# A change to a kernel

A Trainium2 kernel in raw Bass. Each change is traced through the code before it is run; then its result is given, and at the end why.

## The inputs

From the reference program:

~~~python
D_MODEL = 1024
BATCH = 1
SEQ = 512
DEPTH = 2
HEAD_DIM = 64
ROPE_DIMS = HEAD_DIM // 4
ROPE_THETA = 500000.0
Q_BLOCK = 128
CONV_W = 3
CONV_WIDTH = 512
DIFF_HEADS = 4
DIFF_V_DIM = 2 * HEAD_DIM
NSA_HEADS = 8
NSA_GROUPS = 2
NSA_HPG = NSA_HEADS // NSA_GROUPS
CMP_BLOCK = 32
CMP_STRIDE = 16
SEL_BLOCK = 64
SEL_TOPK = 16
N_LOCAL_SEL = 2
WINDOW = 512
PHI_HIDDEN = 128
BRANCH_WIDTH = 512
N_BRANCHES = 3
D_FF = 2816
ALPHA = (2 * DEPTH) ** 0.25
BETA = (8 * DEPTH) ** -0.25
LN_EPS = 1e-5
NEG = -1e30
BIG = 1e30
COL_SIZES = (CONV_WIDTH, CONV_WIDTH, CONV_WIDTH,
             DIFF_HEADS * 2 * HEAD_DIM, DIFF_HEADS * 2 * HEAD_DIM, DIFF_HEADS * DIFF_V_DIM,
             NSA_HEADS * HEAD_DIM, 6 * NSA_GROUPS * HEAD_DIM, N_BRANCHES * NSA_HEADS,
             N_BRANCHES * D_MODEL)
D_IN = sum(COL_SIZES)
SPLIT_POINTS = tuple(int(c) for c in np.cumsum(COL_SIZES)[:-1])
N_MIXERS = 2
N_A_LAYERS = (DEPTH + 1) // 2
N_B_LAYERS = DEPTH // 2
RMS_EPS = 1e-6
def setup_inputs(seed=0):
    out = dict(first_inputs(seed))
    for name, value in second_inputs(seed + 1).items():
        if name != "x":
            out[name + "_2"] = value
    return out
def setup_inputs(seed=0):
    import zlib
    import numpy as np
    out = dict(_drawn_inputs(seed))
    spreads = {}
    factors = {'diff_lambda': 2.957,
     'diff_subln': 6.569,
     'ffn_conv_b': 3.234,
     'a_gate_b_2': 8.0,
     'b_w1_2': 8.0,
     'b_w2_2': 8.0,
     'b_a0_2': 3.055,
     'b_a1_2': 3.023,
     'b_a2_2': 3.154,
     'b_gn_b_2': 8.0,
     'nsa_cmp_pos': 4.416,
     'a_conv_b_2': 3.256,
     'a_b_out_2': 3.48}
    for name, (base, spread) in spreads.items():
        noise = np.random.default_rng([zlib.crc32(name.encode()), seed]).standard_normal(out[name].shape)
        drawn = base * np.exp(spread * noise) if base else spread * noise
        out[name] = __import__('jax').numpy.asarray(drawn.astype(out[name].dtype))
    for name, factor in factors.items():
        out[name] = (out[name] * factor).astype(out[name].dtype)
    return out
~~~

## The kernel

This version passes the check below. Parts that the changes do not touch are left out, as marked.

~~~python
import concourse.bass as bass
from concourse import mybir
from concourse.alu_op_type import AluOpType as ALU
from contextlib import ExitStack
import math
import numpy as np
F32 = mybir.dt.float32
F32R = mybir.dt.float32r
ACT = mybir.ActivationFunctionType
AXX = mybir.AxisListType.X
P = 128
S = 512
D = 1024
KT = D // P
# ... lines 15 to 45 left out
VSG_N = 2 * P + 3 * NH
PCOL = {}
_at = 0
for _name, _n in (("conv_a", 12), ("subln", 1), ("ln1_g", 8), ("ln1_b", 8), ("ln2_g", 8), ("ln2_b", 8),
                  ("up_w", 2 * FT * 3), ("up_b", 2 * FT), ("pos", 2 * CMP_BLOCK), ("phi_w2k", P), ("phi_w2v", HD),
                  ("lam", 4 * HD), ("lam_init", 1), ("lam_keep", 1)):
    PCOL[_name] = (_at, _n)
    _at += _n
NPAR = _at
CCOL = {}
_at = 0
for _name, _n in (("ident", P), ("rot", P), ("maskneg", P), ("mean", P), ("cmask", ST * NCMP),
                  ("cvalid", ST * NCMP), ("cos", S), ("sin", S), ("eps", 1)):
    CCOL[_name] = (_at, _n)
    _at += _n
NCST = _at
S2 = 256
MH, MT = 4, 2
F2T = 4 * KT
RMS_EPS, GN_EPS = 1e-6, 64e-5
LRU_C = 8.0
K0 = math.exp(-0.5)
RC = S // P
# ... lines 69 to 74 stand in the diff
HALF = F2T // 2
C_HUP, C_HDN = HALF, 2 * KT
B_MFF = C_MQ + C_MK + C_MV + C_MO
C_TAIL = B_MFF + 2 * (C_HUP + C_HDN)
B_LRU = DEPTH * CPL
B_TAIL0 = B_LRU + C_LRU_IN + C_LRU_GATE + C_LRU_OUT
B_RWKV = B_TAIL0 + C_TAIL
B_LORA = B_RWKV + KT
B_V = B_LORA + C_LORA
B_R = B_V + KT
B_RWO = B_R + KT
B_TAIL1 = B_RWO + C_RWO
N_CHUNKS = B_TAIL1 + C_TAIL
SPLIT_RUNS = ((B_LRU, C_LRU_IN), (B_LRU + C_LRU_IN + C_LRU_GATE, C_LRU_OUT + C_TAIL),
              (B_TAIL1 - C_RWO, C_RWO + C_TAIL))
SPL = CPL - C_PHI
def n_split(c):
    if c < CPL:
        return c if c <= B_PHI else c - C_PHI
    return DEPTH * SPL + sum(min(max(c - b, 0), n) for b, n in SPLIT_RUNS)
HI0 = KT
SRC = {n: KT * i for i, n in enumerate(("lru_in", "lru_out", "q0", "o0", "up0", "rwo", "q1", "o1", "up1"))}
NHR = D // HD
# ... lines 98 to 107 left out
for _name, _n in (("mask1", 2 * P), ("mask2", 2 * P), ("upper", SUB), ("lower", SUB), ("reset", S), ("ones", P), ("sel", 2 * NHR - 2)):
# ... lines 109 to 123 left out
def build(nc, a, out, stop=None):
    ctx = ExitStack()
    with ctx:
# ... lines 127 to 131 left out
        def both(name, shape):
            base = -(-nc.sbuf_base // 32) * 32
            whole = sb(name, shape)
            return whole, nc.alloc_sbuf_tensor_at(name + "_r", shape, F32R, offset=base)
        ARENA = 73
        arena_base = -(-nc.sbuf_base // 32) * 32
        sb("arena", [P, ARENA, S])
        def over(name, first, n, dt=F32):
            return nc.alloc_sbuf_tensor_at(name, [P, n, S], dt, offset=arena_base + first * S * 4)[:]
# ... lines 141 to 145 left out
        Z = over("Z", 16, 28)
        PROB, PT = Z[:, 0:8, :], Z[:, 8:12, :]
        Y, YL = over("Y", 44, 12), over("Y_lo", 44, 12, F32R)
        SCR = Y[:, 4:12, :]
# ... lines 150 to 152 left out
        def tiles(*parts):
            return [t[:, i, :] for t in parts for i in range(t.shape[1])]
        SWAP = over("SWAP", 68, 2)
        NB = NG * NCMP
        BLK = SCR[:, 0:4, :].rearrange("p t s -> p (t s)")[:, 0:2 * 2 * 8 * NB].rearrange("p (a h e b) -> p a h e b", a=2, h=2, e=8)
        HB = SCR[0:NB, 6, 0:2 * P].rearrange("p (a h) -> p a h", a=2)
        YH = tiles(over("Y_hi_a", 28, 4, F32R), over("Y_hi", 16, 8, F32R))
        YLs = tiles(over("Y_lo_a", 44, 4, F32R), over("Y_lo_b", 24, 4, F32R), over("Y_lo_c", 36, 4, F32R))
        RS = sb("RS", [P, S])
        G0 = tiles(over("G0_a", 68, 5), over("G0_b", 53, 3))
        GATES = G0 + tiles(over("G1_a", 64, 4), over("G1_b", 32, 4), over("G2_a", 48, 4), over("G2_b", 40, 2), over("G2_c", 52, 1)) + [RS[:]]
        M, ML = G0, tiles(over("M_lo_a", 68, 5, F32R), over("M_lo_b", 53, 3, F32R))
        MR = tiles(over("M_hi", 56, KT, F32R))
        T1 = over("T1", 60, KT)
        FH, FL, FHR = over("F", 16, FT), over("F_lo", 16, FT, F32R), over("F_hi", 16 + FT, FT, F32R)
        FHRF = FHR.bitcast(F32)
        T = over("T", 8, KT)
        N, NL = over("N", 56, KT), over("N_lo", 56, KT, F32R)
        ZL2 = over("Z_lo", 16, 28, F32R)
        HW, HL = over("H", 16, HALF), over("H_lo", 16, HALF, F32R)
        HR = over("H_hi", 16 + HALF, HALF, F32R)
        HRF = HR.bitcast(F32)
        PART = over("PART", 48, KT)
# ... lines 176 to 182 stand in the diff
        H = sb("PHI", [P, 2, NG, NCMP])
        KCC = sb("KCC", [P, 32])
        VCC = sb("VCC", [32, NG, HD])
        CS = sb("CS", [P, ST, NH, NCMP])
        CM = sb("CM", [P, 4, ST * NH])
        AM = sb("AM", [P, 2, 4, 4])
        LAM = sb("LAM", [P, 2 * HD + 8])
        MS = sb("MS", [P, 2, ST * DH])
        LE = sb("LE", [P, 2, 2, 2, P + 2])
        def cst(name):
            c, n = CCOL[name]
            return CST[:, c:c + n]
        def par(name, i=0, n=None):
            c, m = PCOL[name]
            return PAR[:, c + i:c + (m if n is None else i + n)]
        landed = [sem(f"landed{j}") for j in range(RING)]
        used = sem("used")
        x_in = [sem(f"x_in{h}") for h in range(2)]
        cst_in = sem("cst_in")
        par_in = sem("par_in")
        x_ready = sem("x_ready")
        out_done = sem("out_done")
        zc = sem("zc")
# ... lines 206 to 248 left out
        LRU = sb("LRU", [P, 4, KT])
        MID = sb("MID", [P, 3, KT, RC])
        YC_ADD = LE[:].rearrange("p a b c t -> p (a b c t)")[:, 0:HPG * HD]
        MN = MEMT.rearrange("p t n -> p (t n)").rearrange("p (k s) -> p k s", k=KT)
        CST2 = CST2T.rearrange("p t n -> p (t n)")
        MK = Z[:, 8:12, :].rearrange("p k s -> p (k s)").rearrange("p (k s) -> p k s", k=KT)
        MV = Z[:, 12:16, :].rearrange("p k s -> p (k s)").rearrange("p (k n) -> p k n", k=2)
        MNH, MNL = [t.rearrange("p t n -> p (t n)").rearrange("p (k s) -> p k s", k=KT) for t in (MEM_HI, MEM_LO)]
        MNHF = MNH.bitcast(F32)
        MP = T[:, 0:4, :].rearrange("p k s -> p (k s)").rearrange("p (u h s) -> p u h s", u=2, h=MH)
        SPARE = RHF[:].rearrange("p j (e s) -> p (j e) s", e=2)
        VSGF = VSG[:].rearrange("p t n -> p (t n)")
        CSF = CS[:].rearrange("p t h n -> p (t h n)")
        cos0 = CCOL["cos"][0]
        MIX = [[T[:, n, :] for n in range(KT)], [SPARE[:, n, :] for n in range(KT)]]
        TW, TA_, TG = Y[0:HD, 8, :], Y[HD:P, 8, :], Y[:, 10, :]
        AR = over("AR", 8, 2 * KT).rearrange("p (a n) s -> p a n s", a=2)
        BH, KH, VH = Y[:, 0:KT, :], Z[:, 8:16, :], Z[:, 16:24, :]
        G2W = CST[:, cos0:cos0 + D]
        LEF = LE[:].rearrange("p a b c t -> p (a b c t)")
        STAGE = Y[:, 11, :].rearrange("p (i c h t) -> p i c h t", i=2, c=RC, h=2)
        SOLVE = Z[:, 24:28, :].rearrange("p k s -> p (k s)").rearrange("p (i s t) -> p i s t", i=2, s=SUB)
        DIAG = [t.rearrange("p (h t) -> p h t", h=NHR) for t in (VSGF[:, 0:S], VSGF[:, S:2 * S], LEF[:, 0:S], LEF[:, S:2 * S])]
# ... lines 272 to 278 stand in the diff
        LANES = []
        for L in range(2):
            g1 = SPARE[:, 0:2, :] if L == 0 else Z[:, 24:26, :]
            g2 = SPARE[:, 2:4, :] if L == 0 else Z[:, 26:28, :]
            xt, bktok = (SPARE[:, 4, :], SPARE[:, 5, :]) if L == 0 else (Y[:, 11, :], over("BKTOK", 72, 1)[:, 0, :])
            LANES.append(dict(
                g1=g1.rearrange("p k s -> p (k s)").rearrange("p (q a t) -> p q a t", q=QU, a=2),
                g2=g2.rearrange("p k s -> p (k s)").rearrange("p (q a t) -> p q a t", q=QU, a=2),
                xt=xt.rearrange("p (q t) -> p q t", q=QU), bktok=bktok.rearrange("p (a n c) -> p a n c", a=2, n=2),
                vtok=CSF[:, L * 256:L * 256 + 256].rearrange("p (n c) -> p n c", n=2),
                sh=(CSF[:, 512:768] if L == 0 else CST[:, CCOL["rot"][0]:CCOL["rot"][0] + 2 * P]).rearrange("p (n h i) -> p n h i", n=2, h=2)))
        ROWS = VSGF[0:NHR, 0:S]
        CAST = LE[:].rearrange("p a b c t -> p (a b c t)")[0:NHR, 0:D]
        TMP = [RS[:], over("TMP", 72, 1)[:, 0, :]]
        STATE = PAR[:, 0:KT * HD].rearrange("p (n i) -> p n i", n=KT)
        def par2(name, i=0, n=None):
            c, m = P2COL[name]
            return PAR2[:, c + i:c + (m if n is None else i + n)]
        def cst2(name, i=0, n=None):
            c, m = C2COL[name]
            return CST2[:, c + i:c + (m if n is None else i + n)]
        par2_in = sem("par2_in")
        cst2_in = sem("cst2_in")
# ... lines 302 to 313 left out
        lru_in = sem("lru_in")
        lru_dve = sem("lru_dve")
        LRU_CONV, LRU_Q, LRU_Y = 0, KT, 2 * KT
        lru_gate = sem("lru_gate")
        lru_rate = sem("lru_rate")
        lru_ea = sem("lru_ea")
        lru_m = sem("lru_m")
        scaled = sem("scaled")
        mq = sem("mq")
        mv = sem("mv")
        m_sc, m_max, m_exp, m_p, m_tr, m_pt, m_o = [sem(f"m_{k}") for k in ("sc", "max", "exp", "p", "tr", "pt", "o")]
        src_hi, src_lo = sem("src_hi"), sem("src_lo")
        mem_hi, mem_lo = sem("mem_hi"), sem("mem_lo")
        mup_r = sem("mup_r")
        mup = sem("mup")
        mix = sem("mix")
        rkv = sem("rkv")
        lora = sem("lora")
        lw = sem("lw")
        la = sem("la")
        kk = {k: sem(f"kk_{k}") for k in ("sum", "root", "cast", "done")}
        cum = sem("cum")
        rw = {k: sem(f"rw_{k}") for k in (
# ... lines 337 to 343 stand in the diff
            for j in range(RING):
                sp.dma_start(ring[:, j, :], a["weights"][j]).then_inc(landed[j], 16)
                if j < 2:
                    half = slice(j * KT // 2, (j + 1) * KT // 2)
                    sp.dma_start(X[:, half, :], a["x"][:, half, :]).then_inc(x_in[j], 16)
            sp.dma_start(CST[:], a["cst"]).then_inc(cst_in, 16)
            sp.dma_start(PAR2[:], a["par2"]).then_inc(par2_in, 16)
            with sp.Fori(1, N_CHUNKS // RING) as q:
                for j in range(RING):
                    sp.wait_ge(used, q * RING + (j + 1 - RING))
                    sp.dma_start(ring[:, j, :], a["weights"][bass.ds(q * RING + j, 1)]
                                 .rearrange("a p c -> (a p) c")).then_inc(landed[j], 16)
            for n in range(0, KT, 2):
                sp.wait_ge(xr2, 6 * KT + n + 2)
                sp.dma_start(out[:, n:n + 2, :], X[:, n:n + 2, :]).then_inc(out_done, 16)
            sp.wait_ge(out_done, KT // 2 * 16)
        @block.tensor
        def _(pe):
            mm = nc.tensor.matmul
            def arrived(quad, j):
                pe.wait_ge(landed[j], quad * 16 + 16)
            def three(o, lh, ll, rh, rl, start, stop):
                mm(o, lh, rh, start=start, stop=False)
# ... lines 367 to 815 left out
                ins.then_inc(rw["lora_a"] if n < KT - 1 else used, 1)
            pe.wait_ge(mix, 5 * KT)
            pe.wait_ge(lw, KT)
            pe.wait_ge(la, 3 + KT)
            pe.wait_ge(rw["g2"], 1)
            pe.sem_inc(used, 1)
            pe.wait_ge(kk["root"], 2)
            def kk_cast(n):
                if n >= 2:
                    pe.wait_ge(kk["done"], n - 1)
                head_cast(4 + n % 2, n).then_inc(kk["cast"], 1)
            def diagonal_grams(n):
                pe.wait_ge(rw["hat"], n + 1)
                if n >= 1:
                    pe.wait_ge(rw["ext"], n)
                for c in range(RC):
                    for h in range(2):
                        rows, t = slice(h * HD, h * HD + HD), slice(c * P, c * P + P)
                        ins = mm(ps[:, 6 + h, t], BH[rows, n, t], AR[rows, 1, n, t], start=True, stop=True)
                ins.then_inc(rw["gram"], 1)
            kk_cast(0)
            kk_cast(1)
            for n in range(KT):
# ... lines 839 to 846 stand in the diff
                if n >= 2:
                    pe.wait_ge(rw["bv"], n - 1)
                mm(ps[:, 4 + n % 2, :], cst2("ones"), TMP[n % 2], start=True, stop=True).then_inc(rw["bonus"], 1)
            for n in range(KT):
                c = B_R + n
                if n < RING:
                    pe.wait_ge(rkv, 2 * KT + n + 1)
                else:
                    pe.wait_ge(rw["r"], n - RING + 1)
                arrived(c // RING, c % RING)
# ... lines 857 to 866 stand in the diff
            def unit(u):
                c, n0, L = u // 4, 2 * (u % 4), u % 2
                return LANES[L], 4 * L, n0, slice(c * P, c * P + P), c
            def heads():
                for q in range(QU):
                    yield q, q // 2, slice((q % 2) * HD, (q % 2) * HD + HD)
            def turn_tokens(u):
                B, o, n0, t, c = unit(u)
                if u >= 2:
                    pe.wait_ge(rw["yc"], u - 1)
                pe.wait_ge(rw["r"], n0 + 2)
                for e, src in enumerate((BH, KH)):
                    for n in range(2):
                        ins = nc.tensor.transpose(ps[:, o, (2 * e + n) * P:(2 * e + n) * P + P], src[:, n0 + n, t], cst("ident"))
                ins.then_inc(rw["tr"], 1)
                for n in range(2):
                    ins = nc.tensor.transpose(ps[:, o + 1, n * P:n * P + P], VH[:, n0 + n, t], cst("ident"))
                ins.then_inc(rw["tr"], 1)
                if u >= 2 and c < RC:
                    pe.wait_ge(rw["st"], min(u - 1, 4 * (RC - 1)))
                if u >= 3:
                    pe.wait_ge(rw["out"], u - 2)
                for q, n, rows in heads():
# ... lines 890 to 904 left out
            def blocks_below(u):
                B, o, n0, t, c = unit(u)
                for q in range(QU):
                    ins = mm(ps[:, o + 3, q * HD:q * HD + HD].rearrange("p (b j) -> p b j", b=2), B["g1"][:, q, 1, :],
                             X0[:, q, :].rearrange("p (b j) -> p b j", b=2)[:, :, 0:SUB], start=True, stop=True)
# ... lines 910 to 963 left out
            def outputs(u):
# ... lines 965 to 973 left out
                if c < RC - 1:
# ... lines 975 to 1005 left out
        def _(act):
# ... lines 1007 to 1027 left out
            def layer_norm(l, i, bias, following):
# ... lines 1029 to 1033 left out
                av(RS[:], QSUM, ACT.Sqrt, bias=cst("eps")).then_inc(s["act"], 1)
                for n in range(KT):
                    act.wait_ge(s["y"], at * KT + n + 1)
                    av(XH[:, n, :], X[:, n, :], ACT.Identity, bias=par(bias, n, 1)).then_inc(s["hi"], 1)
# ... lines 1038 to 1054 left out
            for l in range(DEPTH):
# ... lines 1056 to 1099 left out
                def exps(u):
# ... lines 1101 to 1104 left out
                    for m in range(4):
                        ins = av(PROB[:, (u % 2) * 4 + m, 0:W], ps[:, m, 0:W], ACT.Exp, bias=AM[:, u % 2, 1, m:m + 1],
# ... lines 1107 to 1115 left out
                for u in range(NU):
# ... lines 1117 to 1126 left out
                    if u == U_SEL + 3:
                        act.wait_ge(at_out, l * NU + U_SEL)
                        av(SCR[:, 0:4, :], YB.rearrange("p t h d -> p t (h d)"), ACT.Square).then_inc(yb_step, 1)
                        for c in range(4):
                            av(YH[c], Y[:, c, :], ACT.Copy).then_inc(y_hi, 1)
                    if u == U_SEL + 5:
                        act.wait_ge(yb_step, l * 4 + 2)
                        av(MS[:, 1, :], MS[:, 0, :], ACT.Sqrt, bias=cst("eps"), scale=1.0 / P).then_inc(yb_step, 1)
# ... lines 1135 to 1155 left out
                def up(i, first):
                    for e in range(2):
                        act.wait_ge(up_h, l * FT + i * 2 + (e + 1))
                        for v in range(2):
# ... lines 1160 to 1164 left out
                            av(T1[:, j, :], ps[:, j, :], ACT.Identity, bias=PAR[:, bass.ds(f + PCOL["up_b"][0], 1)],
# ... lines 1166 to 1189 left out
            def root(i, bank=5, cols=S):
                act.wait_ge(rms_var, i + 1)
                av(RS[:, 0:cols], ps[:, bank, 0:cols], ACT.Sqrt, bias=par2("rms_eps")).then_inc(rms_std, 1)
# ... lines 1193 to 1207 left out
            def out_tiles(first, i, gain, bank=0, bias=None):
                for n in range(KT):
# ... lines 1210 to 1213 left out
                    if bias is None:
                        squared(i, n, o)
                        av(N[:, n, :], o, ACT.Copy, scale=gain[:, n:n + 1]).then_inc(t_ready, 1)
                    else:
                        squared(i, n, o, bias=par2(bias, n, 1))
                        av(N[:, n, :], o, ACT.Identity, scale=gain[:, n:n + 1], bias=GB[:, n:n + 1]).then_inc(t_ready, 1)
                    if n:
                        ahead((first + n) // RING, n % RING)
            def copies(first, tiles, dst, at, done, func=ACT.Copy, cols=S, bias=None, bank=0, split=True, end=None):
                def quad(i):
                    for j in range(RING):
# ... lines 1225 to 1227 left out
                        kw = {} if bias is None else {"bias": PAR2[:, bass.ds(i * RING + (bias + j), 1)]}
# ... lines 1229 to 1237 left out
            def tail(l):
# ... lines 1239 to 1257 left out
                def exps(qi):
# ... lines 1259 to 1261 left out
                    for h in range(MH):
                        ins = av(MP[:, qi % 2, h, :], ps[:, 2 * (qi % 2) + h // 2, (h % 2) * S2:(h % 2) * S2 + S2], ACT.Exp,
                                 bias=AM[:, qi % 2, 1, h:h + 1], scale=(MT * P) ** -0.5, accum_out=AM[:, qi % 2, 2, h:h + 1])
# ... lines 1265 to 1322 left out
            def lru_tiles(*tiles):
                for n in tiles:
                    act.wait_ge(scaled, 4 + n + 1)
                    av(Z[:, n, :], Z[:, n, :], ACT.Gelu_apprx_tanh if n < KT else ACT.Identity, bias=par2("b_in", n, 1)).then_inc(lru_in, 1)
# ... lines 1327 to 1339 left out
            def lru_gates(*chunks):
                for c in chunks:
                    act.wait_ge(used, B_LRU + C_LRU_IN + c + 1)
                    for b in range(4):
                        n = (c % 2) * 4 + b
                        av((Y if c < 2 else T)[:, n, :], ps[:, 4 * (c % 2) + b, :], ACT.Sigmoid,
                           bias=par2("gate_b", (c // 2) * KT + n, 1)).then_inc(lru_gate, 1)
# ... lines 1347 to 1349 left out
            for n in range(KT):
                av(Z[:, 8 + n, :], Y[:, n, :], ACT.Tanh, scale=LRU[:, 2, n:n + 1]).then_inc(lru_ea, 1)
# ... lines 1352 to 1354 left out
            for n in range(KT):
                av(N[:, n, :], Y[:, n, :], ACT.Exp, scale=LRU[:, 1, n:n + 1]).then_inc(lru_ea, 1)
                av(Y[:, n, :], Y[:, n, :], ACT.Exp, scale=LRU[:, 3, n:n + 1]).then_inc(lru_ea, 1)
# ... lines 1358 to 1362 left out
            out_tiles(B_LRU + C_LRU_IN + C_LRU_GATE, 2, gain(0, 1), bias="b_out")
# ... lines 1364 to 1385 left out
            for n in range(KT):
                act.wait_ge(lora, 2 + n)
                av(N[:, n, :], ps[:, n % 4, :], ACT.Sigmoid, bias=par2("w0", n, 1)).then_inc(lw, 1)
# ... lines 1389 to 1392 left out
                av(Y[:, n, :], ps[:, 4 + n % 4, :], ACT.Sigmoid, bias=par2("a0", n, 1)).then_inc(la, 1)
            def exps(n):
# ... lines 1395 to 1399 left out
                av(Z[:, 24 + n % 4, :], N[:, n, :], ACT.Exp, scale=K0)
                av(N[:, n, :], N[:, n, :], ACT.Exp, scale=-K0)
                if n >= 2:
                    act.wait_ge(rw["hat"], n - 1)
                av(Y[:, 8 + n % 2, :], Y[:, n, :], ACT.Identity, scale=par2("k_a", n, 1), bias=GB[:, n:n + 1]).then_inc(rw["exp"], 1)
            def values(n):
                act.wait_ge(used, B_V + n + 1)
                av(VH[:, n, :], ps[:, (B_V + n) % 4, :], ACT.Copy).then_inc(rkv, 1)
            def diagonal(n):
                act.wait_ge(rw["gram"], n + 1)
                if n >= 2:
                    act.wait_ge(rw[f"out{n % 2}"], n // 2 * 16)
                for h in range(2):
                    for b in range(P // SUB):
                        rows = slice(b * SUB, b * SUB + SUB)
                        ins = av(STAGE[rows, n % 2, :, h, :], ps[rows, 6 + h, :].rearrange("p (c t) -> p c t", c=RC)[:, :, rows], ACT.Copy)
                ins.then_inc(rw["ext"], 1)
                act.wait_ge(rw["cut"], n + 1)
                act.dma_start(D1[n].rearrange("c h p t -> p (c h) t"), STAGE[:, n % 2].rearrange("p c h t -> p (c h) t")).then_inc(rw[f"out{n % 2}"], 16)
            act.wait_ge(la, 3 + KT)
            exps(0)
            exps(1)
            for n in range(KT):
# ... lines 1423 to 1456 stand in the diff
            def tokens_copied(u):
                B, o, n0, t = unit(u)
                act.wait_ge(rw["tr"], 2 * u + 1)
                av(B["bktok"].rearrange("p a n c -> p (a n c)"), ps[:, o, :], ACT.Copy)
                act.wait_ge(rw["tr"], 2 * u + 2)
                av(B["vtok"].rearrange("p n c -> p (n c)"), ps[:, o + 1, 0:2 * P], ACT.Copy).then_inc(rw["tok"], 1)
            def x0_turned(u):
                B, o, n0, t = unit(u)
                act.wait_ge(rw["xt0"], u + 1)
                av(B["xt"].rearrange("p q t -> p (q t)"), ps[:, o + 2, :], ACT.Copy).then_inc(rw["xt0c"], 1)
            def below_copied(u):
                B, o, n0, t = unit(u)
                act.wait_ge(rw["z"], u + 1)
                z = ps[:, o + 3, 0:QU * HD].rearrange("p (q b j) -> p q b j", q=QU, b=2)
                for b in range(2):
                    rows = slice(b * HD + SUB, b * HD + 2 * SUB)
                    ins = av(ZI[rows, :, b * HD:b * HD + SUB], z[rows, :, b, :], ACT.Copy)
                ins.then_inc(rw["zc"], 1)
            def inverse_copied(u):
                B, o, n0, t = unit(u)
                act.wait_ge(rw["xt1"], u + 1)
                av(B["xt"].rearrange("p q t -> p (q t)"), ps[:, o + 2, :], ACT.Copy).then_inc(rw["xt1c"], 1)
            def right_copied(u, rows, ready, done):
                B, o, n0, t = unit(u)
                act.wait_ge(rw[ready], u + 1)
                av(PU[rows, 0].rearrange("p (n h) i -> p n (h i)", n=2), ps[rows, o:o + 2, 0:P], ACT.Copy).then_inc(rw[done], 1)
            def solution_copied(u, rows, ready, done):
                B, o, n0, t = unit(u)
                act.wait_ge(rw[ready], u + 1)
                av(PU[rows, 1].rearrange("p q i -> p (q i)"), ps[rows, o + 2, 2 * P:4 * P], ACT.Copy).then_inc(rw[done], 1)
            def output_copied(u):
                B, o, n0, t = unit(u)
                act.wait_ge(rw["y"], u + 1)
                av(YTOK.rearrange("p (n h) i -> p n (h i)", n=2), ps[:, o:o + 2, 0:P], ACT.Copy).then_inc(rw["yc"], 1)
            def output_squared(u):
                act.wait_ge(rw["center"], u + 1)
                av(YSQ, YTOK, ACT.Square).then_inc(rw["sq"], 1)
            def output_root(u):
                act.wait_ge(rw["var"], u + 1)
                av(GN3, GN2, ACT.Sqrt, bias=par2("gn_eps"), scale=1.0 / HD).then_inc(rw["root"], 1)
            def output_high(u):
                B, o, n0, t = unit(u)
                act.wait_ge(rw["out"], u + 1)
                ins = av(AH[:, n0:n0 + 2, t], BH[:, n0:n0 + 2, t], ACT.Copy)
                if u < 4 * (RC - 1):
                    ins.then_inc(rw["hi"], 1)
                else:
                    ins.then_inc(src_hi, 2)
# ... lines 1505 to 1515 stand in the diff
                if after:
                    tokens_copied(u + 1)
                else:
                    round_chunk(B_RWO // RING, 0)
                if u >= 1:
                    output_squared(u - 1)
                solution_copied(u, upper, "ut", "utc")
                if after:
                    x0_turned(u + 1)
                else:
                    round_chunk(B_RWO // RING, 1)
                right_copied(u, lower, "pb", "pbc")
                if after:
                    below_copied(u + 1)
                if u >= 1:
                    output_root(u - 1)
                solution_copied(u, lower, "ub", "ubc")
                if after:
# ... lines 1534 to 1541 stand in the diff
            output_squared(RU - 1)
            output_root(RU - 1)
            output_high(RU - 1)
            last_slot(B_RWO // RING)
            out_tiles(B_RWO, 8, gain(1, 1))
            root(8)
            tail(1)
        @block.vector
        def _(dve):
            v = nc.vector
            tt, ts, stt = v.tensor_tensor, v.tensor_scalar, v.scalar_tensor_tensor
            def remainder(lo, whole, hi, done, each=1):
                tt(lo, whole, hi, ALU.subtract).then_inc(done, each)
            def layer_norm(l, i, gain, bias, done, each):
                s, at = ln, l * 2 + i
                def less(*tiles):
                    for n in tiles:
                        tt(X[:, n, :], X[:, n, :], MEAN, ALU.subtract)
                dve.wait_ge(s["act"], at * LN_ACT + LN_MCOPY)
                less(0)
                dve.wait_ge(s["act"], at * LN_ACT + LN_MSQ)
                dve.wait_ge(s["sums"], at * 3 + LN_SQMEAN)
                tt(QSUM, ps[:, 5, :], SQ[KT % 2], ALU.subtract).then_inc(s["dve"], 1)
# ... lines 1565 to 1567 left out
                for t in range(KT + 1):
# ... lines 1569 to 1573 left out
                    if t >= 1:
                        n = t - 1
                        dve.wait_ge(s["hi"], at * KT + n + 1)
                        stt(XL[:, n, :], X[:, n, :], par(bias, n, 1), XHF[:, n, :], ALU.add, ALU.subtract).then_inc(done, each)
# ... lines 1578 to 1674 left out
            for l in range(DEPTH):
# ... lines 1676 to 1686 left out
                for c in range(4):
                    ts(Y[:, c, :], SCR[:, 4 + c, :], par("conv_a", 8 + c, 1), None, ALU.mult)
                for k in (1, 0):
                    dve.drain()
                    for c in range(4):
                        y = Y[:, c, 2 - k:S]
                        stt(y, SCR[:, 4 + c, 0:S - 2 + k], par("conv_a", 4 * k + c, 1), y, ALU.mult, ALU.add)
                dve.drain()
                for c in range(4):
                    tt(Y[:, c, :], Y[:, c, :], Z[:, Z_AB + c, :], ALU.mult)
# ... lines 1697 to 1757 left out
                for u in range(NU):
# ... lines 1759 to 1765 left out
                    if u == U_SEL + 4:
                        dve.wait_ge(yb_step, l * 4 + 1)
                        v.tensor_reduce(MS[:, 0, :], SCR[:, 0:4, :].rearrange("p t (h d) -> p (t h) d", h=DH), AXX, ALU.add).then_inc(yb_step, 1)
                        for c in range(4):
                            dve.wait_ge(y_hi, l * Y_N + c + 1)
                            remainder(YLs[c], Y[:, c, :], YH[c].bitcast(F32), y_lo)
# ... lines 1772 to 1985 left out
            for n0 in range(0, KT, 2):
# ... lines 1987 to 1992 left out
                for n in pair:
                    dve.wait_ge(lru_ea, KT + 2 * n + 2)
                    v.tensor_tensor_scan(Z[:, 16 + n, :], Y[:, n, :], T[:, n, :], 0.0, ALU.mult, ALU.add)
# ... lines 1996 to 2003 left out
            def mixed(m, mu, n):
                stt(MIX[m % 2][n], Y[:, n, :], par2("mu", mu * KT + n, 1), N[:, n, :], ALU.mult, ALU.add).then_inc(mix, 1)
            ts(GB[:], par2("k_a"), -1.0, 1.0, ALU.mult, ALU.add)
            inverse_root(7)
            for n0 in range(0, KT, 2):
# ... lines 2009 to 2011 left out
                for n in (n0, n0 + 1):
                    tt(Y[:, n, 1:S], N[:, n, 0:S - 1], N[:, n, 1:S], ALU.subtract)
                    ts(Y[:, n, 0:1], N[:, n, 0:1], -1.0, None, ALU.mult)
# ... lines 2015 to 2029 left out
            def decay(n):
# ... lines 2031 to 2034 left out
                t4 = t.rearrange("p (c t) -> p c t", c=RC)
                v.tensor_copy(MID[:, 0:2, n, :], t4[:, :, P // 2 - 1].unsqueeze(1).to_broadcast([P, 2, RC]))
                tt(MID[:, 2, n, :], t4[:, :, P - 1], t4[:, :, P // 2 - 1], ALU.subtract)
                tt(N[:, n, :].rearrange("p (c t) -> p c t", c=RC), t4, t4[:, :, P // 2 - 1:P // 2].to_broadcast([P, RC, P]),
# ... lines 2039 to 2045 left out
            for n in range(KT):
# ... lines 2047 to 2052 left out
                tt(k, k, Y[:, 8 + n % 2, :], ALU.mult)
# ... lines 2054 to 2057 left out
                a4, e4 = [x.rearrange("p (c t) -> p c t", c=RC) for x in (a, N[:, n, :])]
# ... lines 2059 to 2061 left out
            def r_hat(n):
                dve.wait_ge(used, B_R + n + 1)
                tt(AR[:, 0, n, :], ps[:, (B_R + n) % 4, :], N[:, n, :], ALU.mult).then_inc(rw["r"], 1)
                dve.drain()
                if n >= 2:
                    dve.wait_ge(rw["bonus"], n - 1)
                stt(TMP[n % 2], AR[:, 0, n, :], par2("r_k", n, 1), KH[:, n, :], ALU.mult, ALU.mult).then_inc(rw["prod"], 1)
            def bonus_value(n):
                dve.wait_ge(rkv, 4 + KT + n + 1)
                dve.wait_ge(rw["bonus"], n + 1)
                tt(N[:, n, :], VH[:, n, :], ps[:, 4 + n % 2, :], ALU.mult).then_inc(rw["bv"], 1)
            def solve(i, first, end):
                m = SOLVE[:, i]
                for s in range(first, end):
                    if s == 0:
                        v.memset(m.rearrange("p s t -> p (s t)")[:, ::SUB + 1], 1.0)
                        dve.drain()
                    rows, cols = SUB - 1 - s, s + 1
                    t = SOLVE_TMP[:, 0:rows * cols].rearrange("p (t r) -> p t r", t=rows)
                    tt(t, m[:, s, s + 1:SUB].unsqueeze(2).to_broadcast([P, rows, cols]),
                       m[:, s, 0:cols].unsqueeze(1).to_broadcast([P, rows, cols]), ALU.mult)
                    dve.drain()
                    ins = tt(m[:, s + 1:SUB, 0:cols], m[:, s + 1:SUB, 0:cols], t, ALU.add)
                    if s == SUB - 2:
# ... lines 2086 to 2106 stand in the diff
                return LANES[L], 4 * L, n0, slice(c * P, c * P + P), c
            def masked(u, bank, ready, mask, dst, done):
                B, o, n0, t, c = unit(u)
                dve.wait_ge(rw[ready], u + 1)
                m = cst2(mask).rearrange("p (a t) -> p a t", a=2).unsqueeze(1).to_broadcast([P, 2, 2, P])
                for h in range(2):
                    ins = tt(B[dst][:, h:QU:2], ps[:, o + bank + h, :].rearrange("p (n a t) -> p n a t", n=2, a=2), m, ALU.mult)
                ins.then_inc(rw[done], 1)
            def per_head(t):
                return t.unsqueeze(2).to_broadcast([P, QU, HD])
            def centered(u):
                dve.wait_ge(rw["yc"], u + 1)
                v.tensor_reduce(GN1, YTOK, AXX, ALU.add)
                dve.drain()
                stt(YTOK, per_head(GN1), -1.0 / HD, YTOK, ALU.mult, ALU.add).then_inc(rw["center"], 1)
            def variance(u):
                dve.wait_ge(rw["sq"], u + 1)
                v.tensor_reduce(GN2, YSQ, AXX, ALU.add).then_inc(rw["var"], 1)
            def normed(u):
                dve.wait_ge(rw["root"], u + 1)
                v.reciprocal(GN3, GN3)
                dve.drain()
                tt(YTOK, YTOK, per_head(GN3), ALU.mult).then_inc(rw["yn"], 1)
            def gated(u):
                B, o, n0, t, c = unit(u)
                bank = 4 * ((u + 1) % 2) + 3
                dve.wait_ge(rw["bias"], n0 + 2)
# ... lines 2134 to 2138 left out
            def output_low(u):
                B, o, n0, t, c = unit(u)
                if c < RC - 1:
# ... lines 2142 to 2145 left out
                if c == RC - 1:
# ... lines 2147 to 2168 left out
            for u in range(RU):
# ... lines 2170 to 2187 left out
                if u < 4 * (RC - 1):
# ... lines 2189 to 2198 left out
        def _(pool):
            def remainder(split, j):
                pool.wait_ge(w_hi, split + 1)
                nc.gpsimd.tensor_tensor(RL[:, j, :], ring[:, j, :], RH[:, j, :].bitcast(F32), ALU.subtract).then_inc(w_lo, 1)
            def remainders(split, quads):
                with pool.Fori(0, quads) as i:
                    for j in range(RING):
                        remainder(split + i * RING + j, j)
            for l in range(DEPTH):
                W0 = l * SPL
                remainders(W0, B_DV // RING)
                for c in (B_DV, B_DV + 1, B_DV2, B_DV2 + 1):
                    remainder(W0 + n_split(c), c % RING)
                remainders(W0 + n_split(B_MERGE), (CPL - B_MERGE) // RING)
            for first, n in SPLIT_RUNS[:2]:
                remainders(n_split(first), n // RING)
            for n in range(KT):
                pool.wait_ge(rw["ext"], n + 1)
                d = STAGE[:, n % 2].rearrange("p c h t -> p (c h) t")
                nc.gpsimd.tensor_tensor(d, d, cst2("upper").unsqueeze(1).to_broadcast([P, 2 * RC, SUB]), ALU.mult).then_inc(rw["cut"], 1)
            pool.wait_ge(rw["hat"], KT)
            nc.gpsimd.memset(X0, 0.0)
            nc.gpsimd.tensor_copy(ZI, cst("ident").unsqueeze(1).to_broadcast([P, QU, P]))
            for L in range(2):
                nc.gpsimd.memset(LANES[L]["sh"], 0.0)
# ... lines 2224 to 2231 stand in the diff
                    rows = slice(b * SUB, b * SUB + SUB)
                    ins = nc.gpsimd.tensor_tensor(X0[rows, :, rows], DIAG[c][rows, h:h + QU, :],
                                                  cst2("lower")[rows].unsqueeze(1).to_broadcast([SUB, QU, SUB]), ALU.mult)
                ins.then_inc(rw["x0"], 1)
            first, n = SPLIT_RUNS[2]
            remainders(n_split(first), n // RING)
def _tiles(w):
    k, n = w.shape
    return w.reshape(k // P, P, n // P, P).transpose(2, 1, 0, 3)
def _blocks(w, nk):
    t = _tiles(w)
    t = np.concatenate([t, np.zeros((t.shape[0], P, nk - t.shape[2], P), w.dtype)], axis=2) if nk > t.shape[2] else t
    return t.reshape(t.shape[0], P, nk * P)
def _rows(w):
    k, n = w.shape
    full = np.zeros((k, 512), w.dtype)
    full[:, :n] = w
    return full.reshape(k // 256, 2, P, 512).transpose(0, 2, 1, 3).reshape(k // 256, P, CHUNK)
def _chunks(t):
    return t.reshape(-1, P, CHUNK) if t.shape[2] == CHUNK else \
        t.reshape(t.shape[0], P, t.shape[2] // CHUNK, CHUNK).transpose(0, 2, 1, 3).reshape(-1, P, CHUNK)
def _cols(v):
    return v.reshape(-1, P).T
# ... lines 2255 to 2314 left out
def second_constants():
# ... lines 2316 to 2318 left out
    b = np.arange(SUB)[None]
    part = {
        "mask1": np.concatenate([r <= c, np.ones((P, P))], axis=1), "mask2": np.concatenate([r <= c, r < c], axis=1),
        "upper": r % SUB < b, "lower": r % SUB >= b, "reset": np.tile((np.arange(S) % P != 0)[None], (P, 1)),
# ... lines 2323 to 2348 left out
def kernel(**inputs):
# ... lines 2350 to 2361 left out
    aps = {k: nc.dram_tensor(f"in_{k}", v.shape, F32, kind="ExternalInput").ap() for k, v in arrays.items()}
    out = nc.dram_tensor("out_x", (P, KT, S), F32, kind="ExternalOutput").ap()
# ... lines 2364 to 2366 left out
~~~

## The check

Each version is built for the chip and then run in the instruction-level simulator with its race detector on. The run must end, and the outputs must be finite and agree with the reference within bounds. A version can fail by a data race, a semaphore race, a deadlock, NaN or inf, wrong values, a read of memory that it has not written, or a refusal by the build. The simulator fills memory that was never written with NaN and refuses most reads of bytes that still belong to an earlier tile.

## Change 1, to the kernel above

~~~diff
--- before.py
+++ after.py
@@ -69,6 +69,7 @@
 QU = 4
 RU = RC * KT * 2 // QU
 SUB = 32
+GRAMS_AT = ((), (0,), (1,), (2,), (3, 4), (5,), (6,), (7,))
 C_LRU_IN, C_LRU_GATE, C_LRU_OUT = 16, 4, 8
 C_RKV, C_LORA, C_RWO = 24, 4, 8
 C_MQ, C_MK, C_MV, C_MO = 8, 8, 8, 8
@@ -176,7 +177,9 @@
         MEMT, CST2T, RELU = over("MEM", 64, 4), over("CST2", 68, 4), over("RELU", 68, 4)
         MEM_HI, MEM_LO = over("MEM_hi", 40, 4, F32R), over("MEM_lo", 52, 4, F32R)
         VSG = sb("VSG", [P, ST, VSG_N])
+        const_base = -(-nc.sbuf_base // 32) * 32
         CONST_R = sb("CONST_R", [P, 2 * P], F32R)
+        SOLVE_TMP = nc.alloc_sbuf_tensor_at("SOLVE_TMP", [P, 2 * P], F32, offset=const_base)
         GSIG = sb("GSIG", [P, ST, 3, NH])
         CST = sb("CST", [P, NCST])
         PAR = sb("PAR", [P, NPAR])
@@ -272,7 +275,6 @@
         X0 = Y[:, 8, :].rearrange("p (q t) -> p q t", q=QU)
         ZI = Y[:, 9, :].rearrange("p (q t) -> p q t", q=QU)
         PU = RS[:].rearrange("p (a q i) -> p a q i", a=2, q=QU)
-        SOLVE_TMP = Y[:, 11, 0:2 * P]
         YTOK = SPARE[:, 6, 0:QU * HD].rearrange("p (q i) -> p q i", q=QU)
         YSQ = SPARE[:, 7, 0:QU * HD].rearrange("p (q i) -> p q i", q=QU)
         GN1, GN2, GN3 = [SPARE[:, 7, QU * HD + i * QU:QU * HD + i * QU + QU] for i in range(3)]
@@ -337,7 +339,8 @@
             "lora_a", "g2", "exp", "hat", "gram", "ext", "cut", "out0", "out1", "in", "solved", "back", "diag", "r", "prod", "bonus", "bv", "bias",
             "tr", "tok", "g1", "g1m", "x0", "g2g", "g2m", "xt0", "xt0c", "z", "zc", "xt1", "xt1c", "sh", "p", "pt", "ut", "utc", "pb",
             "pbc", "ub", "ubc", "y", "yc", "center", "sq", "var", "root", "yn", "yt", "out", "hi", "s", "st")}
-        D1, D2 = [nc.dram_tensor(n, (KT, RC, 2, P, SUB), F32).ap() for n in ("diag_in", "diag_out")]
+        D1 = nc.dram_tensor("diag_in", (KT, RC, 2, P, SUB), F32).ap()
+        D2 = nc.dram_tensor("diag_out", (2, RC, KT // 2, 2, P, SUB), F32).ap()
         block = ctx.enter_context(nc.Block())
         @block.sync
         def _(sp):
@@ -839,8 +842,8 @@
                 rkv_tile(B_V, n, KT + n, MIX[0])
                 if n + 2 < KT:
                     kk_cast(n + 2)
-                if n >= 1:
-                    diagonal_grams(n - 1)
+                for t in GRAMS_AT[n]:
+                    diagonal_grams(t)
             pe.wait_ge(mix, 6 * KT)
             def bonus(n):
                 pe.wait_ge(rw["prod"], n + 1)
@@ -857,10 +860,9 @@
                 for k in range(KT):
                     ins = mm(ps[:, c % 4, :], w(c % RING, k), MIX[1][k], start=(k == 0), stop=(k == KT - 1))
                 ins.then_inc(used, 1)
-                if n == 0:
-                    diagonal_grams(KT - 1)
-                else:
-                    bonus(n - 1)
+                if n >= 2:
+                    bonus(n - 2)
+            bonus(KT - 2)
             bonus(KT - 1)
             pe.wait_ge(rw["bv"], KT)
             pe.wait_ge(rw["ext"], KT)
@@ -1423,34 +1425,38 @@
                 values(n)
                 if n + 2 < KT:
                     exps(n + 2)
-                if n >= 1:
-                    diagonal(n - 1)
-            diagonal(KT - 1)
-            for i in range(2):
-                act.wait_ge(rw[f"out{i}"], KT // 2 * 16)
+                for t in GRAMS_AT[n]:
+                    diagonal(t)
+            def solve_in(i):
+                for j in range(2):
+                    act.wait_ge(rw[f"out{j}"], (i + 1) * KT // 4 * 16)
+                for c in range(RC):
+                    act.dma_start(SOLVE[c * P // RC:(c + 1) * P // RC, i].rearrange("p s t -> p (s t)"),
+                                  D1[4 * i:4 * i + 4, c].rearrange("n h (b s) t -> n (h b) (s t)", b=P // SUB)).then_inc(rw["in"], 16)
             act.wait_ge(rw["hat"], KT)
-            def by_half(d, i):
-                return d[:, 2 * i:2 * i + 2].rearrange("n c h (b s) t -> n (c h b) (s t)", b=P // SUB)
-            for i in range(2):
-                act.dma_start(SOLVE[:, i].rearrange("p s t -> p (s t)"),
-                              by_half(D1, i)).then_inc(rw["in"], 16)
+            solve_in(0)
+            act.wait_ge(rw["in"], RC * 16)
+            solve_in(1)
             def solved(i):
                 act.wait_ge(rw["solved"], i + 1)
-                act.dma_start(by_half(D2, i),
+                act.dma_start(D2[i].rearrange("c n h (b s) t -> (c n h b) (s t)", b=P // SUB),
                               SOLVE[:, i].rearrange("p s t -> p (s t)")).then_inc(rw["back"], 16)
             def diagonals(i):
                 act.wait_ge(rw["back"], 16 * i + 16)
-                for c in (2 * i, 2 * i + 1):
-                    for h in range(2):
-                        act.dma_start(DIAG[c][:, h::2, :], D2[:, c, h].rearrange("n p t -> p n t")).then_inc(rw["diag"], 16)
+                if i:
+                    act.wait_ge(rw["diag"], RC * 16)
+                for c in range(RC):
+                    act.dma_start(DIAG[c][:, 8 * i:8 * i + 8, :], D2[i, c].rearrange("n h p t -> p (n h) t")).then_inc(rw["diag"], 16)
             def bias(n):
                 act.wait_ge(rw["bv"], n + 1)
                 av(N[:, n, :], N[:, n, :], ACT.Identity, bias=par2("gn_b", n, 1)).then_inc(rw["bias"], 1)
             solved(0)
             diagonals(0)
             av(JUNK[:], par2("rms_eps"), ACT.Sqrt)
-            for n in range(5):
+            for n in range(4):
                 bias(n)
+            solved(1)
+            diagonals(1)
             def unit(u):
                 c, n0, L = u // 4, 2 * (u % 4), u % 2
                 return LANES[L], 4 * L, n0, slice(c * P, c * P + P)
@@ -1505,11 +1511,8 @@
             lower, upper = slice(HD, P), slice(0, HD)
             tokens_copied(0)
             x0_turned(0)
-            solved(1)
             below_copied(0)
             inverse_copied(0)
-            for n in range(5, KT):
-                bias(n)
             for u in range(RU):
                 after = u + 1 < RU
                 right_copied(u, upper, "p", "pt")
@@ -1534,8 +1537,9 @@
                     inverse_copied(u + 1)
                 else:
                     round_chunk(B_RWO // RING, 2)
-                if u == 1:
-                    diagonals(1)
+                if u in (1, 2):
+                    bias(2 * u + 2)
+                    bias(2 * u + 3)
                 if u >= 1:
                     output_high(u - 1)
                 output_copied(u)
@@ -2086,21 +2090,16 @@
                         ins.then_inc(rw["solved"], 1)
                     else:
                         dve.drain()
-            r_hat(0)
-            r_hat(1)
-            bonus_value(0)
-            dve.wait_ge(rw["in"], 32)
-            solve(0, 0, 11)
-            r_hat(2)
-            bonus_value(1)
-            solve(0, 11, 21)
-            r_hat(3)
-            bonus_value(2)
-            solve(0, 21, SUB - 1)
-            for n in range(4, KT):
+            dve.wait_ge(rw["in"], RC * 16)
+            solve(0, 0, SUB - 1)
+            for n in range(KT):
                 r_hat(n)
-                bonus_value(n - 1)
-                solve(1, 8 * (n - 4), min(8 * (n - 4) + 8, SUB - 1))
+                if n >= 2:
+                    bonus_value(n - 2)
+                if n == 0:
+                    dve.wait_ge(rw["in"], 2 * RC * 16)
+                solve(1, 4 * n, min(4 * n + 4, SUB - 1))
+            bonus_value(KT - 2)
             bonus_value(KT - 1)
             def unit(u):
                 c, n0, L = u // 4, 2 * (u % 4), u % 2
@@ -2224,8 +2223,8 @@
             pool.drain()
             for u in range(RU):
                 c, h = u // 4, QU * (u % 4)
-                if u % 8 == 0:
-                    pool.wait_ge(rw["diag"], 64 * (u // 8) + 64)
+                if u in (0, 2):
+                    pool.wait_ge(rw["diag"], RC * 16 * (u // 2 + 1))
                 if u >= 1:
                     pool.wait_ge(rw["z"], u)
                 for b in range(P // SUB):
~~~

### Trace

1. The hunks in order.
 - GRAMS_AT: a schedule for `diagonal_grams` and `diagonal`, 8 entries, tiles 0 to 7 once each.
 - SOLVE_TMP: moves from Y tile 11 to an fp32 alias of CONST_R, [P, 256].
 - D2: shape (2, RC, KT//2, 2, P, SUB); D1 unchanged.
 - PE: grams (banks 6, 7) follow GRAMS_AT; `bonus` (banks 4, 5) lags by two tiles.
 - ACT: `diagonal` follows GRAMS_AT; `solve_in(i)` issues four DMAs on `in`; `solved` and `diagonals` use the new layout; `solved(1)`/`diagonals(1)` move before the units; biases 4 to 7 move into units 1 and 2.
 - DVE: `solve(0)` runs first, `solve(1)` in slices of four; `bonus_value` lags by two.
 - Pool: `diag` waits at u = 0 and 2, values 64 and 128.

2. Is the alias legal and large enough? `const_base` rounds `sbuf_base` to 32 just before CONST_R is allocated, the pattern of `both`. It holds 256 fp32, or 1024 bytes, per partition. `rows, cols = SUB - 1 - s, s + 1` peaks at s = 15: 16*16 = 256. It fits. `tt(t, ...)` writes before the add reads, with a drain between. CONST_R's other readers are in lines left out, so whether it is dead by then cannot be read; this remains an open risk.

3. Do the early grams deadlock? In trip 4 PE issues `kk_cast(6)`, gram 3, gram 4. Gram 4 waits `hat` 5 and `ext` 4. ACT trip 4 runs `values(4)`, `exps(6)`, `diagonal(3)`, which increments `ext` to 4, then `diagonal(4)`, which waits `gram` 5. Tile 4's printed feeders are `kk_cast(4)` in PE trip 2 and `exps(4)` in ACT trip 2, both earlier. In trip 7, gram 7 waits `hat` 8; `kk_cast(7)` and `exps(7)` stand in trip 5, before that trip's gram or diagonal. No cycle among the printed waits.

4. STAGE reuse: `diagonal(4)` waits `out0` at 4//2*16 = 32, so DMAs 0 and 2 have landed before half 0 is rewritten. Pool increments `cut` once per tile, and `diagonal` waits for it before the DMA. Banks 6 and 7 are refilled only after `ext` n. SOLVE_TMP no longer lies in Y 11, so starting the first solve while STAGE still drains touches nothing shared.

5. Can `out` be met by the wrong DMA? `solve_in(0)` waits 32 on both semaphores. DMA 4 was issued only after `out0` reached 32, so 32 means DMAs 0 and 2 landed in full; `out1` likewise for 1 and 3. `solve_in(1)` waits 64, the full total. The `in` counter reaches 64 from four DMAs, and ACT waits 64 before issuing four more; DVE waits 64 and 128. The Trainium skill warns that an intermediate count with several DMAs in flight proves nothing; these waits are for the sum of everything issued so far, so that trap is avoided.

6. Layout. `SOLVE[32c:32c+32, i]` takes `D1[4i:4i+4, c]` as (4, 8, 1024): 32 rows of 1024, order n, h, b. The old form also paired a flat side with a split one. `solved` writes D2[i] with rows (c n h b), 4*4*2*4 = 128, matching SOLVE's partition c*32 + n*8 + h*4 + b. `diagonals(i)` reads D2[i, c] as p (n h) t into columns 8i..8i+7, so the head is 8i+2n+h = 2(4i+n)+h, what the old `h::2` gave. All of D2[i] is written and `back` awaited before the read.

7. Pool: u = 0 and 1 use heads 0..7 of chunk 0, from i = 0; u = 2 starts heads 8..15 and waits 128. `diagonals(1)` first waits `diag` 64, so the two batches cannot mix. Later units are covered by 128.

8. Does `diagonals(0)` now overwrite live LE? DIAG[2] and DIAG[3] lie in LE, which also holds CAST. Its printed PE use is `head_cast`, last tile in trip 5. ACT waited `hat` 8 before this, and hat 7 follows that tile's cast result. No later printed reader exists.

9. DVE/PE loop. At n = 0 `r_hat(0)` needs `used`; it needs no bonus. At n = 2 PE issues `bonus(0)` after tile 2, waiting `prod` 1; `r_hat(2)` waits `bonus` 1 before reusing TMP[0]; `bonus_value(0)` follows. At n = 4 PE's `bonus(2)` waits `bv` 1, given in DVE trip 2. At n = 7, `bonus(5)` waits `bv` 4, given in trip 6 at the earliest needed trip 5. To check that last count: `bonus_value(3)` is in trip 5, making `bv` 4, so it closes by trip 5. The tails `bonus(6)` and `bonus(7)` wait `bv` 5 and 6, given by trips 6 and 7. N[n] is overwritten only after `r_hat(n)` has read it.

10. Slices of `solve(1)`: 0–4, 4–8, …, 28–31, every s once, and s = 30 increments `solved`. Intermediate slices end in a drain. Between `solve(0)`'s unfollowed last add and `solve(1)` lies `r_hat(0)` with its drain.

11. ACT waits `bv` 1..4, then `solved` 2. Do PE or DVE need a later ACT action before that? Of ACT, their loops need only `rkv` (values, done earlier) and `in` (issued earlier). DVE reaches `solved` 2 in trip 7. No cycle.

12. Moved biases: `gated(u)` waits `bias` n0+2: 2, 4, 6, 8 for u = 0..3. Four are done before the units; trip 1 makes 6, trip 2 makes 8. ACT's `output_high(2)`, which needs `gated(2)`, is in trip 3, after count 6; `output_high(1)` in trip 2 needs only 4. `bv` is already complete.

13. SOLVE[1] is lane 1's g2. ACT now waits `back` 32 before `tokens_copied(0)`, earlier than the former placement after `x0_turned(0)`. The remaining order to DVE's unit 1 masks rests partly on unprinted lines; nothing printed weakens it. PE waits `bv` 8 before units, so banks 0..3 are free of `r_hat`.

14. Weighing: no printed fault. The riskiest new access is the SOLVE input while D1 is half written, closed by `act.wait_ge(rw[f"out{j}"], (i + 1) * KT // 4 * 16)`. The unseen readers of CONST_R are the main doubt. The forecast is a pass.

Verdict before the run: it passes the check (chance of passing: 78 in 100).

### Result

The version passed the check.

## Why change 1 passed

A near version deadlocked:

~~~text
DeadlockException: Deadlock detected!
simulate(): machine quiescent with 29 timeline(s) still parked — deadlock:
  core 0 I-11463: parked on SemWait { wait: SyncWait { sync_type: semaphore, id: 242, ant_name: Some("rw_yc"), wait_mode: sem_ge_imm, wait_value: Some(4), wait_reg: None }, receive_overhead_ns: 12 }
  core 0 I-17721: parked on SemWait { wait: SyncWait { sync_type: semaphore, id: 249, ant_name: Some("rw_out"), wait_mode: sem_ge_imm, wait_value: Some(3), wait_reg: None }, receive_overhead_ns: 8 }
[cut]
~~~

From that version to this one:

~~~diff
--- before.py
+++ after.py
@@ -1538,6 +1538,7 @@
                 else:
                     round_chunk(B_RWO // RING, 2)
-                if 4 <= u < 8:
-                    bias(u)
+                if u in (1, 2):
+                    bias(2 * u + 2)
+                    bias(2 * u + 3)
                 if u >= 1:
                     output_high(u - 1)
~~~

The place easiest to break is the timing of biases 4 to 7. The old code issued them before the unit loop; now only `for n in range(4):` runs there. `gated(u)` has `dve.wait_ge(rw["bias"], n0 + 2)`, which is 2, 4, 6, 8 for u = 0 to 3. Unit 2 therefore needs count 6, before ACT's `output_high(2)` in trip 3 can pass `act.wait_ge(rw["out"], u + 1)`, a wait for 3.

The line that keeps it right is `if u in (1, 2):` with its two calls: trip 1 brings the count to 6 and trip 2 to 8, both ahead of trip 3.

The near version had `if 4 <= u < 8: bias(u)`. Its count stayed at 4 until trip 4, but ACT stops in trip 3 on `rw_out` 3, which needs unit 2 gated. ACT waits for DVE and DVE for a later ACT instruction.

The message fits: I-17721 is parked on `rw_out` 3, likely that `output_high(2)`. I-11463 is parked on `rw_yc` 4; `output_copied(3)` stands behind the blocked wait, so the fourth increment never comes. The waiter is likely PE's `turn_tokens(5)`, which waits `yc` for u - 1 = 4; DVE's `centered(3)` waits for the same count, but by this account DVE is already held in `gated(2)`. The message does not print the `rw_bias` wait. The rule comes from the code: an engine's in-order stream cannot supply a count that its own earlier wait depends on.

On a chip. No chip run of this version is shown, and a pass in the simulator leaves that open.

The trace in hindsight. No conclusion is false, but three details are. Step 5 ends by saying that its waits are for the sum of everything issued so far; that holds for ACT's `in` wait, for DVE's wait for 128 and for `solve_in(1)`, but DVE's wait for 64 may pass after ACT, behind its own wait for 64, has issued the next four, and `solve_in(0)` waits 32 on each `out` semaphore after all eight `diagonal` DMAs, 64 on each, have been issued. That wait is sound for the step's other reason: DMA 4 was issued only after `out0` had reached 32, and `out1` likewise. Step 9 first says that `bv` 4 is given in trip 6 and corrects itself to trip 5. In step 13, only `solved(1)` stood after `x0_turned(0)` in the old code; the wait for `back` 32 stood in `diagonals(1)` at `u == 1`, so it did move earlier, but from another place. Step 12 decided it: it took the counts 2, 4, 6, 8 and placed `output_high(2)` in trip 3, the point where the near version stopped. Its "`bv` is already complete" was stated without proof; PE's `pe.wait_ge(rw["bv"], KT)` before the units supports it. The pass settles, for the simulator, the two doubts that rested on left-out lines: CONST_R's other readers in step 2 and the order to lane 1's masks in step 13. Step 14 named the SOLVE input as the riskiest access, though the near run shows the bias placement was the tighter one.

To carry over. When work that feeds a semaphore is moved into a later loop on an in-order engine, compute the count each consumer needs per trip and check that it is issued before that same engine's first wait that depends on the consumer.
